# A change to a kernel

A Trainium2 kernel in raw Bass. Each change is traced through the code before it is run; then its result is given, and at the end why.

## The inputs

From the reference program:

~~~python
D_MODEL = 1024
BATCH = 1
SEQ = 512
DEPTH = 1
N_META = 16
D_MIX = D_MODEL
HEAD_DIM = 64
D_ATTN = D_MIX // 2
N_ATTN_HEADS = D_ATTN // HEAD_DIM
D_CONV = D_MIX - D_ATTN
N_CONV_GROUPS = D_CONV // HEAD_DIM
CONV_WIDTH = 3
D_FF = 4 * D_MODEL
Q_BLOCK = 128
EPS = 1e-5
NEG_INF = -1e30
D_IN_PROJ = 3 * D_ATTN + N_ATTN_HEADS + 3 * D_CONV
DEPTH_2 = 2
N_A_LAYERS = DEPTH_2 // 2
N_B_LAYERS = DEPTH_2 - N_A_LAYERS
PLE_DIM = 256
SSM_DIM = D_MODEL
SSM_GROUP_DIM = 16
SSM_GROUPS = SSM_DIM // SSM_GROUP_DIM
SSM_STATE = 64
SSM_CHUNK = 128
N_HEADS = 8
REL_BUCKETS = 32
REL_MAX_EXACT = REL_BUCKETS // 2
REL_MAX_DIST = 128
D_FF_2 = 2816
NEG_INF_2 = -1e30
EPS_2 = 1e-6
_drawn_inputs = setup_inputs
def setup_inputs(seed=0):
    out = dict(first_inputs(seed))
    for name, value in second_inputs(seed + 1).items():
        if name != "x":
            out[name + "_2"] = value
    return out
def setup_inputs(seed=0):
    import zlib
    import numpy as np
    out = dict(_drawn_inputs(seed))
    spreads = {}
    factors = {'out_norm_g': 3.296,
     'norm_mlp_g': 3.592,
     'ssm_norm_2': 5.74,
     'ssm_lambda_re_2': 64.0,
     'k_norm_2': 5.32,
     'attn_norm_2': 4.479,
     'q_norm_2': 3.967,
     'lambda_q1_2': 3.354,
     'lambda_k1_2': 6.48,
     'lambda_k2_2': 7.095,
     'ffn_conv_b_2': 2.773,
     'ple_norm_2': 5.587,
     'subln_2': 3.409}
    for name, (base, spread) in spreads.items():
        noise = np.random.default_rng([zlib.crc32(name.encode()), seed]).standard_normal(out[name].shape)
        drawn = base * np.exp(spread * noise) if base else spread * noise
        out[name] = __import__('jax').numpy.asarray(drawn.astype(out[name].dtype))
    for name, factor in factors.items():
        out[name] = (out[name] * factor).astype(out[name].dtype)
    return out
~~~

## The kernel

This version passes the check below. Parts that the changes do not touch are left out, as marked.

~~~python
from contextlib import ExitStack
import numpy as np
import concourse.bass as bass
from concourse import mybir
F32 = mybir.dt.float32
F32R = mybir.dt.float32r
BF16 = mybir.dt.bfloat16
ACT = mybir.ActivationFunctionType
ALU = mybir.AluOpType
AX_X = mybir.AxisListType.X
P = 128
D = 1024
KT = D // P
SEQ = 512
META = 16
TOK = META + SEQ
# ... lines 17 to 29 left out
U_SSM = 96
# ... lines 31 to 52 left out
class Unit:
    def __init__(self, c, i=0, step=4):
        self.c, self.i, self.step = c, i, step
    def n(self, k=0):
        return self.c + k + self.step * self.i
    def ahead(self, k):
        return Unit(self.c + k, self.i, self.step)
    @property
    def slot(self):
        return self.c % 4
    @property
    def round(self):
        return self.c // 2 + self.step // 2 * self.i
class Count:
    def __init__(self, sem):
        self.sem, self.base, self.i, self.rate = sem, 0, 0, 0
# ... lines 69 to 80 left out
def ge(eng, sem, value):
    if not (isinstance(value, int) and value <= 0):
        eng.wait_ge(sem, value)
def one(t, k):
    return t[:, bass.ds(k, 1), :] if not isinstance(k, int) else t[:, k:k + 1, :]
def program(nc, A, out):
    with ExitStack() as ctx:
        build(nc, A, out, ctx)
def build(nc, A, out, ctx):
    def sb(name, shape, dt=F32, c=ctx):
        return c.enter_context(nc.sbuf_tensor(name, shape, dt))
    def sem(name):
        return ctx.enter_context(nc.semaphore(name))
    FALL = TOK + META
# ... lines 95 to 192 left out
    with ExitStack() as c:
# ... lines 194 to 196 left out
        spread2 = sb("spread2", [16, KT * P], F32, c)
# ... lines 198 to 213 left out
    fall = nc.dram_tensor("fall", (8, FALL), F32, kind="Internal").ap()
    scratch = nc.dram_tensor("scratch", (8, 640), F32, kind="Internal").ap()
# ... lines 216 to 224 left out
    h_fin = sem("h_fin")
# ... lines 226 to 229 left out
    xhi_ok = sem("xhi_ok")
    xlo_ok = sem("xlo_ok")
    rt_ok = sem("rt_ok")
    rstd_ok = sem("rstd_ok")
    consts_ok = sem("consts_ok")
    wf_ok = sem("wf_ok")
    wflo_ok = sem("wflo_ok")
    f_mm = sem("f_mm")
    f_act = sem("f_act")
    f_ok = sem("f_ok")
    vt_mm = sem("vt_mm")
    q1_ok = sem("q1_ok")
    q1lo_ok = sem("q1lo_ok")
    v1_mm = sem("v1_mm")
    v1_ok = sem("v1_ok")
    fall_out = sem("fall_out")
    fall_in = [sem(f"fall_in{k}") for k in range(2)]
    spread_in = sem("spread_in")
    conv_ok = sem("conv_ok")
    s1_mm = sem("s1_mm")
    n1_ok = sem("n1_ok")
    x1_ok = sem("x1_ok")
    t1_mm = sem("t1_mm")
    t1_ok = sem("t1_ok")
    o1_mm = sem("o1_mm")
    km_ok = sem("km_ok")
    t1m_ok = sem("t1m_ok")
    o1_ok = sem("o1_ok")
    o1s_ok = sem("o1s_ok")
    o1d_ok = sem("o1d_ok")
    o1_rt = sem("o1_rt")
    c1_rt = sem("c1_rt")
    y1_ok = sem("y1_ok")
    y1_mm = sem("y1_mm")
    h1_hi = sem("h1_hi")
    h1_lo = sem("h1_lo")
    c1_sq = sem("c1_sq")
    c1_mm = sem("c1_mm")
    c1_inv = sem("c1_inv")
    c1_b = sem("c1_b")
    c1_y = sem("c1_y")
    c1_hi = sem("c1_hi")
    c1_lo = sem("c1_lo")
    s_mm = sem("s_mm")
    nb_ok = sem("nb_ok")
    exp_ok = sem("exp_ok")
    nrm_ok = sem("nrm_ok")
    pt_mm = sem("pt_mm")
    pt_ok = sem("pt_ok")
    pv_mm = sem("pv_mm")
    hn_sq = sem("hn_sq")
    hn_mm = sem("hn_mm")
    hn_rt = sem("hn_rt")
    hn_inv = sem("hn_inv")
    hn_b = sem("hn_b")
    hn_y = sem("hn_y")
    hn_hi = sem("hn_hi")
    hn_lo = sem("hn_lo")
    ay_ok = sem("ay_ok")
    ahi_ok = sem("ahi_ok")
    alo_ok = sem("alo_ok")
    dve_did = sem("dve_did")
    act_did = sem("act_did")
    pool_did = sem("pool_did")
    pool = Count(pool_did)
# ... lines 295 to 301 stand in the diff
    den_ok = sem("den_ok")
    inv_ok = sem("inv_ok")
    dt_ok = sem("dt_ok")
    pads_ok = sem("pads_ok")
    e_out = sem("e_out")
    vb_out = sem("vb_out")
    cp_out = sem("cp_out")
    ev_in = [sem(f"ev_in{k}") for k in range(2)]
    cp_in = [sem(f"cp_in{k}") for k in range(3)]
    m4_ok = sem("m4_ok")
    vb_mm = sem("vb_mm")
    g_mm = sem("g_mm")
    vl_ok = sem("vl_ok")
    tl_ok = sem("tl_ok")
    v_mm = sem("v_mm")
    v_ev = sem("v_ev")
    xs_ok = sem("xs_ok")
# ... lines 319 to 325 stand in the diff
    sig_ok = sem("sig_ok")
    c0_ok = sem("c0_ok")
    cg_ok = sem("cg_ok")
    gel_ok = sem("gel_ok")
    p_in = sem("p_in")
    phi_ok = sem("phi_ok")
    plo_ok = sem("plo_ok")
    tab_in = sem("tab_in")
    tab_mm = sem("tab_mm")
    tab_ok = sem("tab_ok")
    tab_out = sem("tab_out")
    b_in = [sem(f"b_in{k}") for k in range(2)]
    qk_hi = sem("qk_hi")
    qk_lo = sem("qk_lo")
    lam_v = sem("lam_v")
    lam_mm = sem("lam_mm")
    lam_a = sem("lam_a")
    v2_ok = sem("v2_ok")
    cv_ok = sem("cv_ok")
    sg_ok = sem("sg_ok")
    sgu_ok = sem("sgu_ok")
    o_ok = sem("o_ok")
    fence_at = sem("fence_at")
    stored = sem("stored")
    REAL = slice(META, TOK)
    def vec(name, k=0, lo=0, n=P):
        k = COL[name] + k
        return vecs[lo:lo + n, k:k + 1] if isinstance(k, int) else vecs[lo:lo + n, bass.ds(k, 1)]
    def halves(t):
        return t.rearrange("p (a b) -> p a b", a=2)
    def fence(e, k):
        e.drain().then_inc(fence_at, 1)
        e.wait_ge(fence_at, 4 * k)
    def load_unit(e, u):
        if not (isinstance(u.i, int) and u.n() < 2):
            e.wait_ge(lo_ok, u.n(-1))
        n = u.n()
        src = A["wstream"][bass.ds(n * P, P), :] if not isinstance(n, int) else A["wstream"][n * P:n * P + P, :]
        e.dma_start(raw[:, u.c % 2, :], src).then_inc(raw_in[u.c % 2], 16)
    def split_hi(e, u):
        e.wait_ge(raw_in[u.c % 2], 16 * (u.round + 1))
        if not (isinstance(u.i, int) and u.n() < 4):
            e.wait_ge(unit_mm, u.n(-3))
        e.activation(w_hi[:, u.slot, :], raw[:, u.c % 2, :], ACT.Copy).then_inc(hi_ok, 1)
    def split_lo(e, u):
        e.wait_ge(hi_ok, u.n(1))
        e.tensor_tensor(w_lo[:, u.slot, :], raw[:, u.c % 2, :], w_hi[:, u.slot, :], ALU.subtract)\
            .then_inc(lo_ok, 1)
    def split_ahead(e, u, split):
        if not (isinstance(u.i, int) and u.n() + 2 >= NU):
            split(e, u.ahead(2))
    def products(e, u, bank, hi, lo, k0=0, kt=KT, w0=0, ready=None):
        for k in range(kt):
            w = slice((w0 + k) * P, (w0 + k + 1) * P)
            if ready:
                ready(e, k)
            for n, (wt, x) in enumerate(((w_hi, hi), (w_hi, lo), (w_lo, hi))):
                last = e.matmul(ps[:, bank, :], wt[:, u.slot, w], x[:, k0 + k, 0:SEQ],
                                start=(k == 0 and n == 0), stop=(k == kt - 1 and n == 2))
        return last
    def unit_pe(e, u, hi, lo, ready=None, kt=KT):
        e.wait_ge(lo_ok, u.n(1))
        e.wait_ge(unit_ev, u.n(-3))
        products(e, u, u.slot, hi, lo, kt=kt, ready=ready).then_inc(unit_mm, 1)
    def ssm_unit_pe(e, m, ready):
        u = Unit(U_SSM + m)
# ... lines 392 to 411 left out
    def square_act(e, n, m, scale=1.0):
        src = h[:, m, REAL]
        if m == 0:
            e.wait_ge(stat_mm, 7 + STEP[n] if n != 2 else 7 + STEP[1])
            e.activation(SUM_AT[n], src, ACT.Square, scale=scale).then_inc(sq_ok, 1)
        else:
            k = sum_no(n, m)
            ge(e, sum_ok, k - 1)
            e.activation(sq[:, k % 2, 0:SEQ], src, ACT.Square, scale=scale).then_inc(sq_ok, 1)
# ... lines 421 to 435 left out
    def x_act(e, n, m, gain, cols=SEQ, hi=x_hi):
        src = h[:, m, TOK - cols:TOK]
        scale = vec(gain, m) if gain else gain_fs[:, m:m + 1]
        e.activation(hi[:, m, 0:cols], src, ACT.Copy, scale=scale).then_inc(xhi_ok, 1)
    def x_dve(e, xn, m, gain, cols=SEQ, hi=x_hi, lo=x_lo):
        src = h[:, m, TOK - cols:TOK]
        scale = vec(gain, m) if gain else gain_fs[:, m:m + 1]
        e.wait_ge(xhi_ok, 8 * xn + m + 1)
        e.scalar_tensor_tensor(lo[:, m, 0:cols], src, scale, hi[:, m, 0:cols], ALU.mult,
# ... lines 445 to 477 left out
    def head_spread(e, k):
# ... lines 479 to 483 left out
        e.matmul(ps[:, 6 + k % 2, :], spread2[:, m * P:(m + 1) * P],
# ... lines 485 to 493 left out
    def head_hi(e, k, m):
        e.wait_ge(hn_y, k + 1)
        e.activation(a_hi[:, m, :], t0[:, k % 2, 0:SEQ], ACT.Copy).then_inc(hn_hi, 1)
# ... lines 497 to 502 left out
    def wide_pe(e, u):
# ... lines 504 to 506 left out
        for k in range(KT):
# ... lines 508 to 512 left out
            for n, (wt, x) in enumerate(((w_hi, x_hi), (w_hi, x_lo), (w_lo, x_hi))):
# ... lines 514 to 526 left out
    def f_pe(e):
        e.wait_ge(wflo_ok, 1)
        for k in range(KT):
            for n, (wt, x) in enumerate(((wf_hi, x_hi), (wf_hi, x_lo), (wf_lo, x_hi))):
# ... lines 531 to 579 left out
    def split1_act(e, t):
        to, of = (q1_hi[:, t, :], qkvb[:, t, REAL]) if t < 4 else (k1_hi[:, t - 4, :], qkvb[:, t, :])
        e.wait_ge(unit_ev, t + 1)
        e.activation(to, of, ACT.Copy).then_inc(q1_ok, 1)
# ... lines 584 to 590 left out
    def fall_load(e, p):
        if p >= 2:
            e.wait_ge(n1_ok, 8 * (p - 1))
        src = bass.AP(fall.tensor, fall.offset + 2 * p * FALL, [[0, P], [FALL, 2], [1, FALL]])
        e.dma_start((fall0, fall1)[p % 2][:, :, :], src).then_inc(fall_in[p % 2], 16)
# ... lines 596 to 609 left out
    def values1_act(e, p):
        e.wait_ge(v1_mm, p + 1)
        e.activation(v1[:, p, :, :, 0:HD], ps[:, 5 + p % 2, :].rearrange("p (j h c) -> p j h c", j=4, h=2),
                     ACT.Copy).then_inc(v1_ok, 1)
        for hh in range(2):
            r = slice(32 * hh, 32 * hh + META)
            e.activation(v1m[r, p, hh, 0:HD], ps[r, 7, p * P + HD * hh:p * P + HD * hh + HD], ACT.Copy).then_inc(v1_ok, 1)
# ... lines 617 to 628 left out
    def out1_pe(e, m, order, first=True, last=True):
# ... lines 630 to 633 left out
        for k in order:
# ... lines 635 to 637 left out
            for n, (wt, x) in enumerate(((w_hi, a_hi), (w_hi, a_lo), (w_lo, a_hi))):
# ... lines 639 to 642 left out
    def attention1(e, who):
# ... lines 644 to 811 left out
        def act_turn(g):
# ... lines 813 to 815 left out
            e.activation(pt[:, g % 2, :, 0:N], ps[:, 5:7, 0:N], ACT.Copy).then_inc(t1_ok, 1)
# ... lines 817 to 820 left out
        def act_conv_hi(m):
            e.wait_ge(c1_y, m + 1)
            e.activation(a_hi[:, 4 + m, :], qkvb[:, 12 + m, REAL], ACT.Copy).then_inc(c1_hi, 1)
        def act_hi(p):
            e.wait_ge(y1_mm, p + 1)
            e.activation(a_hi[:, p, :], ps[:, 4 + p, :], ACT.Copy, scale=vec("out_norm", p)).then_inc(h1_hi, 1)
        for i in range(16 + 3):
# ... lines 828 to 841 left out
            elif who == "dve":
# ... lines 843 to 853 left out
                if i < 14:
                    split_ahead(e, Unit(12 + i), split_lo)
# ... lines 856 to 863 left out
            else:
# ... lines 865 to 871 left out
                if i < 14:
                    split_ahead(e, Unit(12 + i), split_hi)
# ... lines 874 to 919 left out
    def hidden_hi(e, n, m):
        e.wait_ge(ay_ok, n + 1)
        e.activation(a_hi[:, m, :], t1[:, m % 2, 0:SEQ], ACT.Copy).then_inc(ahi_ok, 1)
# ... lines 923 to 942 left out
    def spread_at(m, q, j):
        src = st_u[32 * q:32 * q + 32, m % 2, :].rearrange("p (c j) -> p j c", j=4)[:, j:j + 1, :]
        return u_t[32 * j:32 * j + 32, 4 * m + q:4 * m + q + 1, :], src
# ... lines 946 to 1052 left out
                square()
        e.memset(v_b0[:, :, :, :, :, :], 0.0).then_inc(pads_ok, 1)
        e.memset(c_p0[:, :, :, :, :, :], 0.0).then_inc(pads_ok, 1)
        e.wait_ge(pads_ok, 2)
    def unit_length(e, r, i, s, w):
        def do(ins):
            e.wait_ge(pool_did, pool.did(ins))
        do(e.tensor_tensor(s, r, r, ALU.mult))
        do(e.tensor_tensor(w, i, i, ALU.mult))
        do(e.tensor_tensor(s, s, w, ALU.add))
        do(e.tensor_scalar(s, s, -0.5, 1.5, ALU.mult, ALU.add))
        do(e.tensor_tensor(r, r, s, ALU.mult))
        do(e.tensor_tensor(i, i, s, ALU.mult))
    def matrices_pool(e, m):
        pr_ = slice(4 * m, 4 * m + 4)
        for dst, src, pw, n, to, out_ok in ((v_b0, bb, pw_dn, 4, mix_ev[m, :, 1024:2048], vb_out),
                                            (c_p0, c_raw, pw_up, 5, mix_cp[m, :, :], cp_out)):
            w = [mtmp[:, k, 0:64 * n].rearrange("p (q j c) -> p q j c", q=4, j=n) for k in range(4)]
            x = [src[:, k, pr_, :].unsqueeze(2).to_broadcast([P, 4, n, 16]) for k in range(2)]
            y = [pw[:, k, pr_, :].unsqueeze(3).to_broadcast([P, 4, n, 16]) for k in range(3 if n == 5 else 2)]
            im = 2 if n == 5 else 1
            def do(ins):
                e.wait_ge(pool_did, pool.did(ins))
            do(e.tensor_tensor(w[0], x[0], y[0], ALU.mult))
            do(e.tensor_tensor(w[1], x[1], y[1], ALU.mult))
            do(e.tensor_tensor(w[2], x[0], y[im], ALU.mult))
            do(e.tensor_tensor(w[3], x[1], y[0], ALU.mult))
            ge(e, out_ok, 16 * m)
            for g in range(2):
                r = slice(HD * g, HD * g + HD)
                do(e.tensor_tensor(dst[r, 0, :, :, g, :], w[0][r], w[1][r], ALU.subtract))
                do(e.tensor_tensor(dst[r, 1, :, :, g, :], w[2][r], w[3][r],
                                   ALU.subtract if n == 5 else ALU.add))
            e.dma_start(to, dst.rearrange("p k q j g c -> p (k q j g c)")).then_inc(out_ok, 16)
    def tables_out(e):
        for k, t in enumerate((e_r, e_i)):
            e.dma_start(mix_ev[:, :, SEQ * k:SEQ * k + SEQ].rearrange("m p f -> p m f"),
                        t[:, :, :].rearrange("p (m q) c -> p m (q c)", m=8)).then_inc(e_out, 16)
    def tables_stored(e):
        e.wait_ge(e_out, 16 * 2)
        e.wait_ge(vb_out, 16 * 8)
        e.wait_ge(cp_out, 16 * 8)
    def ev_load(e, m):
        e.dma_start(ev[:, m % 2, :], mix_ev[m, :, :]).then_inc(ev_in[m % 2], 16)
    def cp_load(e, m):
        e.dma_start(cp[:, m % 3, :], mix_cp[m, :, :]).then_inc(cp_in[m % 3], 16)
    def decay_pool(e, m):
        e.tensor_copy(m4[:, m % 2, :, 1:P], S(V_M4)[:, 4 * m:4 * m + 4].unsqueeze(2).to_broadcast([P, 4, P - 1]))\
            .then_inc(m4_ok, 1)
    def mixer_tables_pe(e, m):
        b = m % 2
        e.wait_ge(ev_in[b], 16 * (m // 2 + 1))
        ge(e, vl_ok, 2 * m)
        for k in range(2):
            for q in range(4):
                last = e.transpose(ps[:, 4 + k, q * P:(q + 1) * P],
                                   V_B[b][:, k, q, :, :, :].rearrange("p j g c -> p (j g c)"), ident[:, :])
        last.then_inc(vb_mm, 1)
        e.wait_ge(cp_in[m % 3], 16 * (m // 3 + 1))
        ge(e, tl_ok, 4 * m)
        for q in range(4):
            for k in range(2):
                last = e.matmul(ps[0:32, 6, q * P:(q + 1) * P], V_B[b][:, k, q, 3, :, :].rearrange("p g c -> p (g c)"),
                                C_P[m % 3][:, k, q, 0:4, :, :].rearrange("p j g c -> p (j g c)"),
                                start=(k == 0), stop=(k == 1))
# ... lines 1118 to 1125 stand in the diff
        for k in range(2):
            for q in range(4):
                last = e.matmul(ps[:, 2 + k, q * P:(q + 1) * P], v_l[:, k, q, :], u_t[:, 4 * m + q, :],
                                start=True, stop=True)
        last.then_inc(v_mm, 1)
    def mixer_back_pe(e, m):
        e.wait_ge(tl_ok, 4 * m + 4)
        e.wait_ge(xs_ok, m + 1)
        ge(e, ys_ok, 4 * m)
        for q in range(4):
            o = ps[:, 7, q * P:(q + 1) * P]
            e.matmul(o, t_l[:, m % 2, q, :], u_t[:, 4 * m + q, :], start=True, stop=False)
            for k in range(2):
                last = e.matmul(o, C_P[m % 3][:, k, q, 1:5, :, :].rearrange("p j g c -> p (j g c)"),
                                x_s[:, k, q, 0:P], start=False, stop=(k == 1))
        last.then_inc(y_mm, 1)
    def mixer_front_act(e, m):
        e.wait_ge(vb_mm, m + 1)
        ge(e, v_mm, m)
        for k in range(2):
            e.activation(v_l[:, k, :, :].rearrange("p q c -> p (q c)"), ps[:, 4 + k, :], ACT.Copy).then_inc(vl_ok, 1)
        e.wait_ge(g_mm, m + 1)
        if m == 0:
            e.wait_ge(pads_ok, 4)
        ge(e, y_mm, m - 1)
# ... lines 1151 to 1167 stand in the diff
    def mixer_back_act(e, m):
        e.wait_ge(ys_ok, 4 * m + 4)
        g = u_t[:, 4 * m:4 * m + 4, :].rearrange("p q c -> p (q c)")
# ... lines 1171 to 1190 stand in the diff
        e.wait_ge(v_mm, m + 1)
        z = [t2[:, k, 0:SEQ] for k in range(2)]
        cmul(e, dve, z[0], z[1], rotation(m), (ps[:, 2, :], ps[:, 3, :]), T4(SEQ), -1)
        e.drain().then_inc(v_ev, 1)
        e.wait_ge(m4_ok, m + 2)
        for k in range(2):
            n = dve.did(e.tensor_tensor_scan(t0[:, k, 0:SEQ], m4[:, m % 2, :, :].rearrange("p q c -> p (q c)"),
                                             t2[:, k, 0:SEQ], 0.0, ALU.mult, ALU.add))
        e.wait_ge(dve_did, n)
    def mixer_states_dve(e, m):
        ge(e, y_mm, m)
        q4 = lambda t: t.rearrange("p (q c) -> p q c", q=4)
        x = [x_s[:, k, :, 1:P + 1] for k in range(2)]
        cmul(e, dve, x[0], x[1], [q4(t) for t in rotation(m)], (q4(t0[:, 0, 0:SEQ]), q4(t0[:, 1, 0:SEQ])),
             [q4(t) for t in (t1[:, 0, 0:SEQ], t1[:, 1, 0:SEQ], t2[:, 0, 0:SEQ], t2[:, 1, 0:SEQ])])
        e.drain().then_inc(xs_ok, 1)
    def mixer_out_dve(e, m):
        e.wait_ge(y_mm, m + 1)
        for q in range(4):
            e.scalar_tensor_tensor(u_t[:, 4 * m + q, :], u_t[:, 4 * m + q, :], vec("ssm_d", 4 * m + q),
                                   ps[:, 7, q * P:(q + 1) * P], ALU.mult, ALU.add).then_inc(ys_ok, 1)
    def mixer_lo_dve(e, m):
        e.wait_ge(g_hi, m + 1)
        e.tensor_tensor(a_lo[:, m, :], sq[:, m % 2, 0:SEQ], a_hi[:, m, :], ALU.subtract).then_inc(g_lo, 1)
    def glu_act(e, u, m):
        e.wait_ge(unit_mm, u.n(2))
        e.activation(t0[:, m % 2, 0:SEQ], ps[:, (u.slot + 1) % 4, :], ACT.Sigmoid).then_inc(sig_ok, 1)
    def glu_dve(e, u, m):
        e.wait_ge(sig_ok, m + 1)
        e.tensor_tensor(t1[:, m % 2, 0:SEQ], ps[:, u.slot, :], t0[:, m % 2, 0:SEQ], ALU.mult).then_inc(unit_ev, 1)
        e.wait_ge(unit_ev, u.n(1))
        e.tensor_tensor(h[:, m, REAL], h[:, m, REAL], t1[:, m % 2, 0:SEQ], ALU.add).then_inc(unit_ev, 1)
    A0 = 32
    def pair_n(layer, j):
        return FFT * layer + j
    def hidden(g):
        return (a2_hi, a2_lo) if g % 2 else (a_hi, a_lo)
    def up_act(e, layer, g, p0, u, s, norm=None):
        k = s // 2
        at = p0 + 2 * u.i + k
        j = 8 * g + at
        G = pair_n(layer, j)
        if norm is not None:
            split_ahead(e, u, split_hi)
            root_act(e, norm, eps6)
        if s % 2 == 0:
            ge(e, gel_ok, G)
        else:
            e.wait_ge(alo_ok, A0 + G)
        e.wait_ge(unit_ev, u.n(1))
        c = 2 * j + s % 2
        e.activation(t1[:, s % 2, 0:SEQ], t0[:, s % 2, 2:SEQ + 2], ACT.Identity, bias=vec(f"ffn_b{layer}", c),
                     scale=vec(f"ffn_w{layer}", 88 + c)).then_inc(c0_ok, 1)
        if norm is None:
            split_ahead(e, u, split_hi)
        if s % 2 == 0:
            e.wait_ge(cg_ok, G + 1)
            e.activation(t2[:, k, 0:SEQ], t1[:, 0, 0:SEQ], ACT.Gelu_apprx_tanh).then_inc(gel_ok, 1)
        else:
            e.wait_ge(ay_ok, A0 + G + 1)
            e.activation(tile_of(hidden(g)[0], at), t1[:, 1:2, 0:SEQ], ACT.Copy).then_inc(ahi_ok, 1)
    def up_lo(e, layer, g, at):
        n = A0 + pair_n(layer, 8 * g + at) + 1
        hi, lo = hidden(g)
# ... lines 1255 to 1257 left out
    def up_dve(e, layer, g, p0, u, s, norm=None):
# ... lines 1259 to 1263 left out
        if norm is not None:
            split_ahead(e, u, split_lo)
# ... lines 1266 to 1278 left out
        if s % 2 == 0:
            if norm is None:
                split_ahead(e, u, split_lo)
            e.wait_ge(cg_ok, G + 1)
        else:
# ... lines 1284 to 1286 left out
            split_ahead(e, u, split_lo)
    def ffn(e, who, layer, u0, n):
        gain = f"ple_norm{layer}"
        u = u0
        for kind, g, p0, p1 in FFN_ORDER:
# ... lines 1292 to 1315 left out
            else:
                last = g == len(FFG) - 1
                for m in range(KT):
                    v = Unit(u + m)
                    if who == "act":
                        split_ahead(e, v, split_hi)
# ... lines 1322 to 1325 left out
                    elif who == "dve":
                        split_ahead(e, v, split_lo)
# ... lines 1328 to 1337 left out
    def side_operands(e, who, layer):
        if who == "act":
            e.wait_ge(p_in, 16 * (layer + 1))
            e.activation(p_hi[:, :, :], p_raw[:, :, :], ACT.Copy).then_inc(phi_ok, 1)
# ... lines 1342 to 1344 left out
    def side_projection(e, who, layer, u0):
        if who == "act":
            for s in range(2):
                split_ahead(e, Unit(u0 + s), split_hi)
        elif who == "dve":
            for s in range(2):
# ... lines 1351 to 1353 left out
                split_ahead(e, u, split_lo)
# ... lines 1355 to 1364 left out
    def side(e, who, layer, u0, n, after=None, lag=0):
        if who == "act":
            for m in range(KT):
                u = Unit(u0 + m)
                split_ahead(e, u, split_hi)
# ... lines 1370 to 1376 left out
        elif who == "dve":
            for m in range(KT + 1):
                if m < KT:
                    u = Unit(u0 + m)
                    split_ahead(e, u, split_lo)
# ... lines 1382 to 1388 left out
                if m:
# ... lines 1390 to 1393 left out
                    e.tensor_tensor(h[:, j, REAL], h[:, j, REAL], t2[:, j % 2, 0:SEQ], ALU.add).then_inc(h_fin, 1)
# ... lines 1395 to 1403 left out
    def normed(e, who, u0, b, store, gain, hi, lo, ready=None, norm=None, also=None):
# ... lines 1405 to 1415 left out
        for m in range(8 + 1):
            if m < 8:
                u = Unit(u0 + m)
                if who == "act":
                    split_ahead(e, u, split_hi)
# ... lines 1421 to 1427 left out
                elif who == "dve":
                    split_ahead(e, u, split_lo)
# ... lines 1430 to 1449 left out
    def qk_act(e, b, m):
# ... lines 1451 to 1454 left out
        e.activation(to, of, ACT.Copy).then_inc(qk_hi, 1)
# ... lines 1456 to 1463 left out
    def bias_load(e, p):
        if p >= 2:
            e.wait_ge(nb_ok, 8 * (p - 1))
        src = bass.AP(scratch.tensor, scratch.offset + p * 640 + 1, [[1, P], [1, SEQ]])
        e.dma_start((bias0, bias1)[p % 2][:, :], src).then_inc(b_in[p % 2], 16)
    ST = (t0, t1, t2)
    def attention2(e, who):
# ... lines 1471 to 1475 left out
        def pe_scores(g):
# ... lines 1477 to 1480 left out
            for n, (a, b) in enumerate(((q_hi, k_hi), (q_hi, k_lo), (q_lo, k_hi))):
# ... lines 1482 to 1537 left out
        def act_values(p):
            e.wait_ge(vt_mm, p + 1)
            ge(e, pv_mm, 4 * (p - 1))
            e.activation(vtok[:, p % 2, :, :].rearrange("p j c -> p (j c)"), ps[:, 6 + p % 2, :], ACT.Copy)\
                .then_inc(v2_ok, 1)
        def act_turn(g):
# ... lines 1544 to 1547 left out
            e.activation(pt2[:, sl, 0:qt + 1, :].rearrange("p j c -> p (j c)"), ps[:, 4 + sl, 0:N], ACT.Copy)\
# ... lines 1549 to 1577 left out
    def _(sp):
        for n in range(4):
            sp.dma_start(h[:, 2 * n:2 * n + 2, :], A["xT"][:, 2 * n:2 * n + 2, :]).then_inc(h_in[n], 16)
            if n == 0:
                sp.dma_start(vecs[:, :], A["vecs"]).then_inc(first_in, 16)
                sp.dma_start(ones[:, :], A["ones"]).then_inc(first_in, 16)
            if n == 1:
                load_unit(sp, Unit(0))
        load_unit(sp, Unit(1))
        for name, t in (("ident", ident), ("flip", flip), ("mask", mask), ("win", win)):
            sp.dma_start(t[:, :], A[name]).then_inc(consts_in, 16)
        sp.dma_start(wf[:, :, :], A["wf"]).then_inc(consts_in, 16)
        sp.dma_start(rel[:, :], A["rel"]).then_inc(consts_in, 16)
        for s in range(2, 4):
            load_unit(sp, Unit(s))
        with sp.Fori(1, NU // 4) as i:
            for s in range(4):
                load_unit(sp, Unit(s, i))
        for m in range(KT):
            sp.wait_ge(h_fin, 16 + m + 1)
            sp.dma_start(out[:, m, :], h[:, m, REAL]).then_inc(stored, 16)
        sp.wait_ge(stored, 16 * KT)
    @block.gpsimd
    def _(e):
        e.memset(eps5[:, :], 1e-5).then_inc(consts_ok, 1)
        e.memset(eps6[:, :], 1e-6).then_inc(consts_ok, 1)
        e.memset(eps_o[:, :], 1e-6 / (1.0 - LAM) ** 2).then_inc(consts_ok, 1)
        e.memset(eps_f[:, :], 1e-11).then_inc(consts_ok, 1)
        e.memset(ones_e[:, :], 1e-6).then_inc(consts_ok, 1)
        e.wait_ge(consts_ok, 5)
        for m in range(KT):
            e.wait_ge(h_in[m // 2], 16)
            if m:
                e.wait_ge(sq_ok, m)
            ge(e, stat_mm, m - 1)
            e.tensor_tensor(sq[:, m % 2, :], h[:, m, :], h[:, m, :], ALU.mult).then_inc(sq_ok, 1)
        e.wait_ge(sq_ok, 8)
        e.memset(v1[:, :, :, :, HD:HD + 1], 1.0).then_inc(consts_ok, 1)
        e.memset(v1m[:, :, :, :], 0.0).then_inc(consts_ok, 1)
        e.wait_ge(consts_ok, 7)
        for hh in range(2):
            e.memset(v1m[32 * hh:32 * hh + META, :, hh, HD:HD + 1], 1.0).then_inc(consts_ok, 1)
        e.wait_ge(consts_ok, 9)
        system_pool(e)
        e.wait_ge(f_ok, 3)
        e.dma_start(fall, cum8[:, :]).then_inc(fall_out, 16)
        e.wait_ge(fall_out, 16)
        fall_load(e, 0)
        fall_load(e, 1)
        e.dma_start(spread1[:, :], A["spread"][:, 0:SEQ]).then_inc(spread_in, 16)
        system_powers_pool(e)
        fall_load(e, 2)
        fall_load(e, 3)
        e.wait_ge(h1_lo, 4)
        e.dma_start(b_in_[:, :, :, :], A["ssm_bc"][:, 0:2, :, :]).then_inc(bc_in, 16)
        e.dma_start(c_raw[:, :, :, :], A["ssm_bc"][:, 2:4, :, :]).then_inc(bc_in, 16)
        for m in range(1, KT):
            sum_pool(e, 1, m)
        tables_pool(e)
        tables_out(e)
        for m in range(8):
            matrices_pool(e, m)
        tables_stored(e)
        for m in range(2):
            ev_load(e, m)
            cp_load(e, m)
        for m in range(1, KT):
            sum_pool(e, 3, m)
            sum_pool(e, 2, m)
# ... lines 1647 to 1657 stand in the diff
                e.wait_ge(xs_ok, m)
                ev_load(e, m + 1)
                if m >= 2:
# ... lines 1661 to 1677 stand in the diff
        e.wait_ge(tab_out, 16)
        bias_load(e, 0)
        for b in (1, 2):
            for m in range(KT):
                qk_pool(e, b, m)
        fence(e, 1)
        for p in range(1, 8):
            bias_load(e, p)
        fence(e, 2)
        e.wait_ge(hn_lo, 8)
        e.dma_start(p_raw[:, :, :], A["pT"][:, 1, :, :]).then_inc(p_in, 16)
        for n in (7, 8):
            for m in range(1, KT):
                sum_pool(e, n, m)
    @block.scalar
    def _(e):
        e.wait_ge(first_in, 32)
        for m in range(KT):
            e.wait_ge(h_in[m // 2], 16)
            x_act(e, 0, m, "norm_mix", TOK)
            if m in (1, 3):
                split_hi(e, Unit(m // 2))
        e.wait_ge(consts_in, 16 * 6)
        e.wait_ge(consts_ok, 5)
        root_act(e, 0, eps5, TOK)
        e.activation(wf_hi[:, :, :], wf[:, :, :], ACT.Copy).then_inc(wf_ok, 1)
        e.activation(ident_b[:, :], ident[:, :], ACT.Copy).then_inc(wf_ok, 1)
        e.activation(mask_b[:, :], mask[:, :], ACT.Copy).then_inc(wf_ok, 1)
        e.activation(S(V_DT), vecs[:, COL["log_dt"]:COL["log_dt"] + 32], ACT.Exp).then_inc(dt_ok, 1)
        for i in range(12):
            split_ahead(e, Unit(i), split_hi)
            if 2 <= i < 10:
                split1_act(e, i - 2)
            if i == 9:
                f_scalar(e)
                e.wait_ge(par_v, 1)
                e.activation(S(V_MAG), S(V_SH), ACT.Exp).then_inc(par_a, 1)
            if i == 10:
                values1_act(e, 0)
                e.wait_ge(par_v, 2)
                e.activation(S(V_COS), S(V_R), ACT.Sin, scale=0.5).then_inc(par_a, 1)
                e.activation(S(V_SIN), S(V_R), ACT.Sin).then_inc(par_a, 1)
            if i == 11:
                values1_act(e, 1)
        attention1(e, "act")
        for m in range(KT):
            u = Unit(U_OUT1 + m)
            if m >= 2:
                split_ahead(e, u, split_hi)
            e.wait_ge(unit_ev, u.n(1))
            x_act(e, 1, m, "norm_mlp")
            square_act(e, 1, m)
        def ff(u, s):
            split_ahead(e, u, split_hi)
            if s == 0 and isinstance(u.i, int) and u.i == 0:
                root_act(e, 1, eps5)
            if s < 8:
                hidden_hi(e, 8 * u.i + s, s)
        units(e, U_FF, 3, ff, first=1, cycle=16)
        for s in range(16):
            u = Unit(U_FF + 48 + s)
            split_ahead(e, u, split_hi)
            if s < 8:
                hidden_hi(e, 24 + s, s)
            else:
                m = s - 8
                e.wait_ge(unit_ev, u.n(1))
                if m == 0:
                    e.wait_ge(gain_ok, 1)
# ... lines 1747 to 1762 stand in the diff
            u = Unit(U_GLU + 2 * m)
            split_ahead(e, u, split_hi)
            split_ahead(e, u.ahead(1), split_hi)
            glu_act(e, u, m)
            e.wait_ge(unit_ev, u.n(2))
            x_act(e, 4, m, "ffn_norm0")
            square_act(e, 4, m)
        ffn(e, "act", 0, U_FFNA, 5)
        def attn_form(m):
            e.wait_ge(h_fin, 8 + m + 1)
            x_act(e, 6, m, "attn_norm", hi=a_hi)
            square_act(e, 6, m)
        def kv_form(m):
            if m == 0:
                e.wait_ge(unit_mm, U_Q)
            x_act(e, 6, m, "kv_norm")
        side(e, "act", 0, U_GATEA, 5, attn_form, 2)
        normed(e, "act", U_Q, 0, q2, None, None, None, norm=6, also=kv_form)
        e.wait_ge(lam_mm, 1)
        e.activation(small[:, 1, 0:2], ps[:, 7, 0:2], ACT.Exp).then_inc(lam_a, 1)
        normed(e, "act", U_KV, 1, k2, None, None, None)
        normed(e, "act", U_KV + 8, 2, v2, None, None, None)
        fence(e, 1)
        attention2(e, "act")
        fence(e, 2)
        for m in range(8 + 1):
            if m < 8:
                head_sq(e, 16 + m, v2[:, m, :])
            if m == 8:
                head_root(e, 2, P * (1 - LAM) ** 2, eps_o)
        for m in range(8):
            head_hi(e, 16 + m, m)
        for m in range(KT):
            u = Unit(U_WO + m)
            split_ahead(e, u, split_hi)
            e.wait_ge(unit_ev, u.n(1))
            x_act(e, 7, m, "ffn_norm1")
            square_act(e, 7, m)
        ffn(e, "act", 1, U_FFNB, 8)
        side(e, "act", 1, U_GATEB, 8)
    @block.vector
    def _(e):
        e.wait_ge(first_in, 32)
        n = dve.did(e.memset(t2[0:8, 0, :], 1.0))
        k, s = COL["final_norm"], COL["ssm_norm"]
        e.tensor_tensor(gain_fs[:, :], vecs[:, k:k + KT], vecs[:, s:s + KT], ALU.mult).then_inc(gain_ok, 1)
        e.tensor_scalar(gain_q[:, :], vec("q_norm"), HD ** -0.5, None, ALU.mult).then_inc(gain_ok, 1)
        for m in range(KT):
            x_dve(e, 0, m, "norm_mix", TOK)
            if m in (2, 4):
                split_lo(e, Unit(m // 2 - 1))
        e.wait_ge(wf_ok, 1)
        e.tensor_tensor(wf_lo[:, :, :], wf[:, :, :], wf_hi[:, :, :], ALU.subtract).then_inc(wflo_ok, 1)
        root_dve(e, 0, TOK)
        for t in range(12):
            split_ahead(e, Unit(t), split_lo)
            wide_dve(e, Unit(t), qkvb[:, t, :], HD ** -0.5 if t < 4 else None)
            if 3 <= t < 11:
                split1_dve(e, t - 3)
            if t == 8:
                f_dve(e)
                system_dve(e)
            if t == 10:
                f_scan_dve(e)
        attention1(e, "dve")
        for m in range(KT):
            u = Unit(U_OUT1 + m)
            if m >= 2:
                split_ahead(e, u, split_lo)
            add_dve(e, u, m)
            if m:
                x_dve(e, 1, m - 1, "norm_mlp")
        x_dve(e, 1, KT - 1, "norm_mlp")
        def ff(u, s):
            split_ahead(e, u, split_lo)
            if s == 0 and isinstance(u.i, int) and u.i == 0:
                root_dve(e, 1)
            if s < 8:
                relu2_dve(e, u, s)
                if s:
                    hidden_lo(e, 8 * u.i + s - 1, s - 1)
                if s == 7:
                    hidden_lo(e, 8 * u.i + 7, 7)
            else:
                add_dve(e, u, s - 8)
        units(e, U_FF, 3, ff, first=1, cycle=16)
        e.wait_ge(gain_ok, 2)
        for s in range(16):
            ff(Unit(U_FF + s, 3, 16), s)
            if s > 8:
                x_dve(e, 2, s - 9, None)
        x_dve(e, 2, KT - 1, None)
        def final_form(m):
            e.wait_ge(sq_ok, square_no(2, m))
            e.scalar_tensor_tensor(h[:, m, REAL], h[:, m, REAL], vec("final_norm", m), rstd_f[:, :],
                                   ALU.mult, ALU.mult).then_inc(h_fin, 1)
        tables_stored(e)
        e.memset(t_l[:, :, :, :], 0.0).then_inc(pads_ok, 1)
        e.memset(x_s[:, :, :, 0:1], 0.0).then_inc(pads_ok, 1)
        for i in range(KT + 2):
            if i < KT:
                split_ahead(e, Unit(U_SSM + i), split_lo)
            if i == 0:
                root_dve(e, 3)
                e.wait_ge(pads_ok, 4)
# ... lines 1868 to 1884 stand in the diff
        for m in range(KT):
# ... lines 1886 to 1892 stand in the diff
        n = dve.did(e.memset(t0[:, :, 0:2], 0.0))
        e.wait_ge(dve_did, n)
        ffn(e, "dve", 0, U_FFNA, 5)
        side(e, "dve", 0, U_GATEA, 5,
             lambda m: x_dve(e, 5, m, "attn_norm", hi=a_hi, lo=a_lo), 2)
        c = COL["lambdas"]
        e.tensor_tensor(small[:, 0, 0:2], vecs[:, c:c + 4:2], vecs[:, c + 1:c + 4:2], ALU.mult).then_inc(lam_v, 1)
        normed(e, "dve", U_Q, 0, q2, None, None, None, norm=6, also=lambda m: x_dve(e, 6, m, "kv_norm"))
        e.wait_ge(tab_mm, 1)
        for lo, n in ((0, SEQ), (SEQ, P)):
            e.tensor_copy(tab[0:8, lo:lo + n], ps[0:8, 6 + lo // SEQ, 0:n]).then_inc(tab_ok, 1)
        normed(e, "dve", U_KV, 1, k2, (q2, gain_q[:, 0:1]), None, None)
        normed(e, "dve", U_KV + 8, 2, v2, (k2, vec("k_norm")), None, None)
        e.wait_ge(lam_a, 1)
        n = dve.did(e.tensor_tensor(small[:, 2, 0:1], small[:, 1, 1:2], small[:, 1, 0:1], ALU.subtract))
        e.wait_ge(dve_did, n)
        dve.did(e.memset(lam_pair[:, 0:1], 1.0))
        n = dve.did(e.tensor_scalar(lam_pair[:, 1:2], small[:, 2, 0:1], -LAM, None, ALU.add))
        fence(e, 1)
        attention2(e, "dve")
        fence(e, 2)
        head_inverse(e, 2)
        for m in range(8 + 1):
            if m < 8:
                head_scale(e, 16 + m, v2[:, m, :], vec("subln"))
            if m:
                head_lo(e, 16 + m - 1, m - 1)
        for m in range(KT):
            u = Unit(U_WO + m)
            split_ahead(e, u, split_lo)
            add_dve(e, u, m)
            if m:
                x_dve(e, 7, m - 1, "ffn_norm1")
        x_dve(e, 7, KT - 1, "ffn_norm1")
        n = dve.did(e.memset(t0[:, :, 0:2], 0.0))
        e.wait_ge(dve_did, n)
        ffn(e, "dve", 1, U_FFNB, 8)
        side(e, "dve", 1, U_GATEB, 8)
    @block.tensor
    def _(e):
        e.wait_ge(first_in, 32)
        for m in range(4):
            first_stat_pe(e, m)
        for t in range(12):
            wide_pe(e, Unit(t))
            if t == 7:
                f_pe(e)
            if t >= 9:
                values1_pe(e, t - 9)
        attention1(e, "pe")
        for m in range(4, KT):
            out1_pe(e, m, (4, 5, 6, 7, 0, 1, 2, 3))
        def ff(u, s):
            ready = None
            if s == 0 and isinstance(u.i, int) and u.i == 0:
                ready = lambda e, k: e.wait_ge(xlo_ok, 8 + k + 1)
            if s == 8:
                ready = lambda e, k: e.wait_ge(alo_ok, 8 * u.i + k + 1)
            if s < 8:
                unit_pe(e, u, x_hi, x_lo, ready)
            else:
                unit_pe(e, u, a_hi, a_lo, ready)
            if s == 0 and isinstance(u.i, int) and u.i == 0:
                stat_pe(e, 1)
        units(e, U_FF, 3, ff, first=1, cycle=16)
# ... lines 1958 to 1980 left out
        e.wait_ge(tab_in, 32)
# ... lines 1982 to 1997 left out
def lay_out(x):
# ... lines 1999 to 2073 left out
    return {
        "wstream": W.reshape(NU * P, 8 * P), "xT": np.ascontiguousarray(hx.T.reshape(8, P, TOK).transpose(1, 0, 2)),
        "vecs": V, "ones": np.ones((P, P), f), "ident": eye, "flip": np.ascontiguousarray(eye[::-1]), "win": win,
        "spread": np.kron(np.eye(16), np.ones((1, HD))).astype(f),
# ... lines 2078 to 2085 left out
def kernel(**inputs):
# ... lines 2087 to 2090 left out
    A = {n: nc.dram_tensor(f"in_{n}", a.shape, mybir.dt.from_np(a.dtype), kind="ExternalInput").ap()
         for n, a in arrays.items()}
    out = nc.dram_tensor("out", (P, KT, SEQ), F32, kind="ExternalOutput").ap()
    program(nc, A, out)
    got = run_bass_kernel_spmd(nc, [{f"in_{n}": a for n, a in arrays.items()}], core_ids=[0]).results[0]["out"]
    return np.ascontiguousarray(got.transpose(2, 1, 0).reshape(1, SEQ, D))
~~~

## The check

Each version is built for the chip and then run in the instruction-level simulator with its race detector on. The run must end, and the outputs must be finite and agree with the reference within bounds. A version can fail by a data race, a semaphore race, a deadlock, NaN or inf, wrong values, a read of memory that it has not written, or a refusal by the build. The simulator fills memory that was never written with NaN and refuses most reads of bytes that still belong to an earlier tile.

## Change 1, to the kernel above

~~~diff
--- before.py
+++ after.py
@@ -295,7 +295,6 @@
     dve = Count(dve_did)
     act = Count(act_did)
     ut_a = sem("ut_a")
-    ut_p = sem("ut_p")
     par_v = sem("par_v")
     par_a = sem("par_a")
     bc_in = sem("bc_in")
@@ -319,7 +318,6 @@
     y_mm = sem("y_mm")
     ys_ok = sem("ys_ok")
     ge_ok = sem("ge_ok")
-    un_a = sem("un_a")
     un_p = sem("un_p")
     g_hi = sem("g_hi")
     g_lo = sem("g_lo")
@@ -1118,8 +1116,7 @@
         last.then_inc(g_mm, 1)
     def mixer_states_pe(e, m):
         e.wait_ge(vl_ok, 2 * m + 2)
-        e.wait_ge(ut_a, 10 * m + 10)
-        e.wait_ge(ut_p, 6 * m + 6)
+        e.wait_ge(ut_a, 16 * m + 16)
         if m == 0:
             e.wait_ge(rt_ok, STEP[2] + 1)
         ge(e, v_ev, m)
@@ -1151,17 +1148,12 @@
         g = ps[0:32, 6, :].rearrange("p (q c) -> p q c", q=4)
         for j in range(4):
             e.activation(t_l[32 * j:32 * j + 32, m % 2, :, 32 * j:P], g[:, :, 0:P - 32 * j], ACT.Copy).then_inc(tl_ok, 1)
-    POOL_PIECES = ((0, 2), (1, 3), (2, 2), (3, 3), (1, 2), (0, 3))
-    ACT_PIECES = [(q, j) for q in range(4) for j in range(4) if (q, j) not in POOL_PIECES]
     def spread_act(e, m):
-        for q, j in ACT_PIECES:
-            dst, src = spread_at(m, q, j)
-            e.activation(dst, src, ACT.Copy).then_inc(ut_a, 1)
-    def spread_pool(e, m):
-        for i, (q, j) in enumerate(POOL_PIECES):
-            ge(e, ut_p, 6 * m + i - 1)
-            dst, src = spread_at(m, q, j)
-            e.tensor_copy(dst, src).then_inc(ut_p, 1)
+        for q in range(4):
+            for j in range(4):
+                dst, src = spread_at(m, q, j)
+                e.activation(dst, src, ACT.Copy).then_inc(ut_a, 1)
+    DIAGONAL = [(q, (q + d) % 4) for d in (0, 2, 1, 3) for q in ((0, 2, 1, 3) if d % 2 else (0, 1, 2, 3))]
     def gather_at(m, q, j):
         return (sq[32 * q:32 * q + 32, m % 2, 0:SEQ].rearrange("p (c j) -> p j c", j=4)[:, j, :],
                 u_t[32 * j:32 * j + 32, 4 * m + q, :])
@@ -1171,20 +1163,16 @@
         e.activation(g, g, ACT.Gelu_apprx_tanh).then_inc(ge_ok, 1)
         e.wait_ge(ge_ok, m + 1)
         ge(e, g_lo, m - 1)
-        for q, j in ACT_PIECES:
-            dst, src = gather_at(m, q, j)
-            e.activation(dst, src, ACT.Copy).then_inc(un_a, 1)
-        e.wait_ge(un_a, 10 * m + 10)
-        e.wait_ge(un_p, 6 * m + 6)
+        e.wait_ge(un_p, 16 * m + 16)
         e.activation(a_hi[:, m, :], sq[:, m % 2, 0:SEQ], ACT.Copy).then_inc(g_hi, 1)
     def mixer_back_pool(e, m):
         e.wait_ge(ge_ok, m + 1)
         ge(e, g_lo, m - 1)
-        for i, (q, j) in enumerate(POOL_PIECES):
-            ge(e, un_p, 6 * m + i - 1)
+        for i, (q, j) in enumerate(DIAGONAL):
+            ge(e, un_p, 16 * m + i - (i > 0 and not set(DIAGONAL[i]) & set(DIAGONAL[i - 1])))
             dst, src = gather_at(m, q, j)
             e.tensor_copy(dst, src).then_inc(un_p, 1)
-        e.wait_ge(un_p, 6 * m + 6)
+        e.wait_ge(un_p, 16 * m + 16)
     def rotation(m):
         return [ev[:, m % 2, SEQ * k:SEQ * k + SEQ] for k in range(2)]
     def mixer_scan_dve(e, m):
@@ -1647,11 +1635,10 @@
         e.memset(m4[:, :, :, 0:1], 0.0).then_inc(m4_ok, 1)
         e.wait_ge(m4_ok, 1)
         for m in range(KT):
-            ge(e, ut_p, 6 * m)
+            ge(e, ut_a, 16 * m)
             decay_pool(e, m)
             e.wait_ge(m4_ok, m + 2)
             e.wait_ge(unit_ev, U_SSM + m + 1)
-            spread_pool(e, m)
             if m == 0:
                 cp_load(e, 2)
             if m and m < KT - 1:
@@ -1661,17 +1648,16 @@
                     e.wait_ge(y_mm, m - 1)
                     cp_load(e, m + 1)
             if m >= 2:
-                e.wait_ge(ut_p, 6 * m + 6)
                 mixer_back_pool(e, m - 2)
         for m in (6, 7):
             mixer_back_pool(e, m)
         e.wait_ge(g_lo, 8)
-        e.dma_start(spread2[:, :], A["spread"]).then_inc(tab_in, 16)
         e.dma_start(p_raw[:, :, :], A["pT"][:, 0, :, :]).then_inc(p_in, 16)
         for n in (4, 5, 6):
             for m in range(1, KT):
                 sum_pool(e, n, m)
         e.wait_ge(h_fin, 16)
+        e.dma_start(spread2[:, :], A["spread"]).then_inc(tab_in, 16)
         e.dma_start(onehot, A["onehot"]).then_inc(tab_in, 16)
         e.wait_ge(tab_ok, 2)
         e.dma_start(scratch, tab[0:8, :]).then_inc(tab_out, 16)
@@ -1747,16 +1733,18 @@
                 x_act(e, 3, m, None)
                 square_act(e, 3, m, vec("final_norm", m))
                 square_act(e, 2, m)
+        split_ahead(e, Unit(U_SSM), split_hi)
         for i in range(KT + 2):
             if i < KT:
                 u = Unit(U_SSM + i)
-                split_ahead(e, u, split_hi)
                 if i == 0:
                     root_act(e, 3, eps_f)
                     root_act(e, 2, eps5)
                 e.wait_ge(unit_ev, u.n(1))
                 spread_act(e, i)
                 mixer_front_act(e, i)
+                if i + 1 < KT:
+                    split_ahead(e, u.ahead(1), split_hi)
             if i >= 2:
                 mixer_back_act(e, i - 2)
         for m in range(KT):
@@ -1868,17 +1856,16 @@
             if i < KT:
                 u = Unit(U_SSM + i)
                 e.wait_ge(unit_mm, u.n(1))
-                ge(e, ut_a, 10 * (i - 1))
-                ge(e, ut_p, 6 * (i - 1))
+                ge(e, ut_a, 16 * (i - 1))
                 e.tensor_tensor(st_u[:, i % 2, :], ps[:, i % 2, :], rstd[:, 0:SEQ], ALU.mult).then_inc(unit_ev, 1)
             if i == 0:
                 root_dve(e, 2)
             if 1 <= i <= KT:
                 mixer_scan_dve(e, i - 1)
-                mixer_states_dve(e, i - 1)
-                final_form(i - 1)
             if i >= 2:
                 mixer_out_dve(e, i - 2)
+            if 1 <= i <= KT:
+                mixer_states_dve(e, i - 1)
             if i >= 3:
                 mixer_lo_dve(e, i - 3)
         mixer_lo_dve(e, 7)
@@ -1886,7 +1873,12 @@
             u = Unit(U_GLU + 2 * m)
             split_ahead(e, u, split_lo)
             split_ahead(e, u.ahead(1), split_lo)
+            if m == 0:
+                final_form(0)
+            e.wait_ge(h_fin, m + 1)
             glu_dve(e, u, m)
+            if m + 1 < KT:
+                final_form(m + 1)
             if m:
                 x_dve(e, 3, m - 1, "ffn_norm0")
         x_dve(e, 3, KT - 1, "ffn_norm0")
~~~

### Trace

1. The hunks in order.
   - `ut_p` and `un_a` are dropped.
   - `mixer_states_pe` waits `ut_a` at 16m+16.
   - `spread_act` does all 16 pieces from `st_u` to `u_t`, and `spread_pool` goes.
   - `DIAGONAL` replaces the piece lists.
   - After its gelu, `mixer_back_act` only copies `sq` to `a_hi`. `mixer_back_pool` does all 16 gathers from `u_t` to `sq` on `un_p`.
   - The Pool loop waits `ut_a` instead of `ut_p`.
   - The `spread2` load moves behind `h_fin` 16 (`tab_in`).
   - The ACT loop moves its weight splits.
   - The DVE loop puts `mixer_out_dve` before `mixer_states_dve`, and `final_form` moves into the GLU loop (`h`, `rstd_f`, `h_fin`).

2. Spread. Do 16 increments per m match every wait? `spread_act` raises `ut_a` to 16 after m=0, 64 after m=3 and 128 after m=7. `mixer_states_pe` asks 16, 64, 128. DVE rewrites `st_u[:, i % 2, :]` after `ge(e, ut_a, 16 * (i - 1))`: at i=2 that is 16, spread 0 complete, which is the last reader of slot 0; at i=7 it is 96, spread 5 complete, slot 1. The source is ready through `e.wait_ge(unit_ev, u.n(1))`. ACT now also writes the six blocks of `u_t` that Pool wrote. `unit_ev` U_SSM+1 follows DVE's `tables_stored(e)`, so the stores of the Pool-built tables are over before any of these writes. The later users of `u_t` are PE behind `ut_a`, DVE behind `y_mm`, ACT behind `ys_ok` and Pool behind `ge_ok`.

3. Gather order. d=0 gives (0,0),(1,1),(2,2),(3,3); d=2 gives (0,2),(1,3),(2,0),(3,1); d=1 gives (0,1),(2,3),(1,2),(3,0); d=3 gives (0,3),(2,1),(1,0),(3,2). These are 16 distinct pairs, so every quadrant and column phase of `sq` is written. Each piece writes partitions from 32q at column phase j, so no two touch the same bytes.

4. Could Pool copies run unordered in a harmful way? The Trainium skill's GPSIMD page warns that consecutive Pool instructions are no barrier between cores. No gather reads what another gather writes: `u_t` is only read and `sq` only written. The wait is still at least i-1, so at most one predecessor is open, and that one has no quadrant in common. The pairs (3,1)→(0,1), (2,3)→(1,2), (3,0)→(0,3) and (2,1)→(1,0) share a quadrant and wait for i. `i - (bool)` is an integer. At i=0 the wait is 16m, the end of the previous m.

5. Consumers of `sq`. ACT waits `un_p` 16m+16 before its copy into `a_hi`; no ACT piece is left, so dropping `un_a` loses nothing. Rewriting slot m%2 waits `ge(e, g_lo, m - 1)`, so lo(m-2) is done; that lo waited `g_hi` for ACT's copy m-2. Both readers are covered. At m=0 and 1 the wait is void, but Pool has already executed its own `sum_pool` calls on `sq`, and it waits `ge_ok`. ACT reaches gelu only after its squares. `ge_ok` m+1 also orders the in-place gelu before the reads of `u_t`.

6. Pool loop. The reuse of `m4[:, m % 2]` at m needs scan m-2 finished. Pool iteration m-1 waits `xs_ok` m-1, which is states(m-2), and that follows scan m-2 on DVE. For m=7, iteration 6 waits `xs_ok` 6, which is states(5). The removed `ut_p` waits carried none of this.

7. ACT splits. Before, iterations 0..7 split U_SSM+2..U_SSM+9. Now the call ahead of the loop gives +2, and i=0..6 give +3..+9. The sequence is the same, and each split now stands ahead of `mixer_back_act(i - 2)` rather than behind it. At i=0 the split of +3 waits `unit_mm` for U_SSM, satisfied since `unit_ev` U_SSM+1 was met. Its raw slot needs lo of U_SSM+1, done by DVE before its loop. At i=6, +9 needs `unit_mm` U_SSM+6, also past.

8. Is there a cycle between ACT, Pool and DVE? Take iteration M=4. ACT stops in back_act(2) for `un_p` 48. Pool must pass `ut_a` 64 (spread 3, done), `unit_ev` of unit 4 and `xs_ok` 4. DVE iteration 4 needs hi of U_SSM+6, split by ACT at i=3 before back_act(1). It then runs scan(3), out(2) and states(3). Scan(3) needs `v_mm` 4, whose inputs `vl_ok` 8, `ut_a` 64 and `v_ev` 3 are done, and `m4_ok` 5 from decay_pool(3). Out(2) needs `y_mm` 3, whose inputs `xs_ok` 3, `tl_ok` 12 and `ys_ok` 8 come from earlier trips. None needs back_act(2). The PE loop order is left out, but none of its printed waits points at that copy either.

9. Does out(i-2) ahead of states(i-1) demand more than before? Out(2) asks `y_mm` 3; states(3) already asked `ge(e, y_mm, 3)` before. The demand is identical. Out writes only `u_t` and reads bank 7; states use `t0`, `t1`, `t2`, `x_s`. At i=8 come scan(7), out(6), states(7), lo(5); at i=9 out(7), lo(6); then lo(7). All eight are served.

10. `final_form`. At m=0 it runs for 0, then `h_fin` 1 is awaited, GLU adds, and `final_form(1)` follows. For m=3 the wait is 4, met by `final_form(3)` issued in trip 2. At m=7 the wait is 8 and nothing more is issued. GLU therefore adds onto the scaled `h` as before. Earlier readers of `h[:, m]` on ACT are its copy and squares, with the square of pass 2 last, which `square_no(2, m)` covers. `square_act(e, 4, m)` may already have raised `sq_ok`, but only past a value already reached. ACT's next read of `h[:, m]` waits `unit_ev` u.n(2), behind GLU's add. Pool's `h_fin` 16 keeps its total of 8 plus 8.

11. `rstd_f` must now live through the GLU trips. Its placement is left out. If it shares bytes with a later buffer, the writers to examine are `spread2` and `p_raw`. `spread2` now loads after `h_fin` 16, behind every `final_form`. `p_raw` still loads after `g_lo` 8, possibly before `final_form(7)`; the printed lines do not show an overlap, so this stays a residual doubt.

12. Is `spread2` loaded in time? `head_spread` consumes it in the normed passes. PE waits `tab_in` 32, the sum of both loads, and only the full 32 means both landed, whichever DMA ends first. DVE waits `tab_mm` before the pass that scales `q2`. Pool's `h_fin` 16 needs layer-0 side work only, which has no printed use of `spread2`, so no cycle appears. Any wait on `tab_in` inside the omitted `head_spread` lines is not visible.

13. Weighing. Counts, slot reuse and wait chains close. The riskiest new access is `final_form(m + 1)` writing `h` while ACT runs on; it closes at `e.wait_ge(sq_ok, square_no(2, m))` together with `e.wait_ge(h_fin, m + 1)` before GLU. The remaining doubt is the unseen layout around `rstd_f`. The forecast is a pass.

Verdict before the run: it passes the check (chance of passing: 80 in 100).

### Result

The version passed the check. It also gave the right result on a Trainium2 chip.

## Why change 1 passed

A near version deadlocked:

~~~text
DeadlockException: Deadlock detected!
simulate(): machine quiescent with 8 timeline(s) still parked — deadlock:
  Core 0: PL waits for DVE, DVE waits for ACT, ACT waits for PL.
  The program has branches, so an instruction said to be still to come may never run.
  Core 0: PL is stuck at I-1286 (DMACopy, kernel.py:1656): h_fin (Sem112) is 5 and must be >= 8. DVE I-5729 (TensorScalarPtr, kernel.py:1846) would add 1, but comes 5 instructions after I-5720, where DVE is stuck; 18 more instructions would add to it.
[cut]
~~~

From that version to this one:

~~~diff
--- before.py
+++ after.py
@@ -1653,6 +1653,4 @@
             mixer_back_pool(e, m)
         e.wait_ge(g_lo, 8)
-        e.wait_ge(h_fin, 8)
-        e.dma_start(spread2[:, :], A["spread"]).then_inc(tab_in, 16)
         e.dma_start(p_raw[:, :, :], A["pT"][:, 0, :, :]).then_inc(p_in, 16)
         for n in (4, 5, 6):
@@ -1660,4 +1658,5 @@
                 sum_pool(e, n, m)
         e.wait_ge(h_fin, 16)
+        e.dma_start(spread2[:, :], A["spread"]).then_inc(tab_in, 16)
         e.dma_start(onehot, A["onehot"]).then_inc(tab_in, 16)
         e.wait_ge(tab_ok, 2)
~~~

The delicate place is the move of `final_form` into the GLU loop. `h_fin` 8 now arrives only as GLU trips advance, since `final_form(m + 1)` follows `glu_dve(e, u, m)`. Those trips need ACT, whose `square_act(e, 4, m)` calls for m ≥ 1 are held by `ge(e, sum_ok, k - 1)`, and the sums of pass 4 come from Pool's `sum_pool(e, n, m)`.

The near version put `e.wait_ge(h_fin, 8)` and the `spread2` load before that sum loop. Its run stopped with Pool at `h_fin` 5 of 8, and DVE waiting for ACT, five instructions before the next increment, likely a `final_form`. The message names the engine cycle; that ACT stood at the `sum_ok` wait is likely, as its wait is not printed.

This version drops that wait and issues `spread2` after `e.wait_ge(h_fin, 16)`, behind `for n in (4, 5, 6)`. Pool can then serve the GLU squares, and `spread2` still lands after all eight `final_form` calls. PE's `e.wait_ge(tab_in, 32)` still counts both loads.

The rule comes from code and message: an engine must not wait for a count whose producers need that engine's later work. Why `spread2` had to follow `final_form` is left out; an overlap with `rstd_f` is likely.

The trace in hindsight. The forecast was right, but the closing reasons miss the central cycle: step 8 tests ACT, Pool and DVE only in the mixer, and no step links the GLU trips to Pool's `sum_pool` for n=4. Steps 11 and 12 come nearest, by placing `spread2` after `h_fin` 16.

Step 12 is false in "needs layer-0 side work only": reaching 16 also takes the eight `final_form` increments, the GLU trips and the layer-0 FFN, with Pool's sums along the way.

The doubt in step 11 rested on the left-out layout, and step 12's on the left-out `head_spread`; the simulator run reported no race or deadlock there, and the chip run gave the right result. Step 10's claim about `square_no` also rests on left-out lines. The other recounted numbers hold.

To carry over. When increments move into a later loop, check every wait on their total, and whether the waiting engine's own later instructions feed that loop. Here a load gated on `h_fin` had to stand behind Pool's sums.
